# A change to a kernel

A Trainium2 kernel in Tile for eight cores. Each change is traced through the code before it is run; then its result is given, and at the end why.

## The inputs

From the reference program:

~~~python
D_MODEL = 1024
BATCH = 1
SEQ = 1024
DEPTH = 1
CHUNK = 64
N_META = 16
Q_BLOCK = 128
D_MIX = D_MODEL
FOX_HEADS = 8
FOX_HEAD_DIM = 64
FOX_WIDTH = FOX_HEADS * FOX_HEAD_DIM
HG_HEADS = 4
HG_EXPAND = 128
HG_HEAD_V = (D_MIX - FOX_WIDTH) // HG_HEADS
HG_K = HG_HEADS * HG_EXPAND
HG_V = HG_HEADS * HG_HEAD_V
D_FF = -(-8 * D_MODEL // (3 * 256)) * 256
EPS = 1e-6
MASK_VALUE = -1e30
LOG_F_MIN = -30.0
IN_SIZES = (FOX_WIDTH, FOX_WIDTH, FOX_WIDTH, FOX_HEADS, HG_K, HG_K, HG_V, HG_V)
IN_COLS = sum(IN_SIZES)
kernel_name = "hymba_fox_hgrn2_hybrid_trunk"
_drawn_inputs = setup_float32
def setup_float32(seed: int = 0) -> dict:
    key = jax.random.key(0)
    ks = jax.random.split(key, 14)
    nrm = lambda k, shape, s: jax.random.normal(k, shape, jnp.float32) * s
    return {
        "x": nrm(ks[0], (BATCH, SEQ, D_MODEL), 1.0),
        "meta": nrm(ks[1], (N_META, D_MODEL), 1.0),
        "norm_mix_w": 1.0 + nrm(ks[2], (DEPTH, D_MODEL), 0.02),
        "w_in": nrm(ks[3], (DEPTH, D_MODEL, IN_COLS), D_MODEL ** -0.5),
        "fox_f_bias": 2.0 + nrm(ks[4], (DEPTH, FOX_HEADS), 0.5),
        "hgrn_lb_raw": nrm(ks[5], (DEPTH, HG_K), 1.0),
        "hgrn_norm_w": 1.0 + nrm(ks[6], (DEPTH, HG_HEAD_V), 0.02),
        "w_out": nrm(ks[7], (DEPTH, D_MIX, D_MODEL), D_MIX ** -0.5),
        "norm_ffn_w": 1.0 + nrm(ks[8], (DEPTH, D_MODEL), 0.02),
        "w_ffn_gate": nrm(ks[9], (DEPTH, D_MODEL, D_FF), D_MODEL ** -0.5),
        "w_ffn_up": nrm(ks[10], (DEPTH, D_MODEL, D_FF), D_MODEL ** -0.5),
        "w_ffn_down": nrm(ks[11], (DEPTH, D_FF, D_MODEL), D_FF ** -0.5),
        "norm_final_w": 1.0 + nrm(ks[12], (D_MODEL,), 0.02),
    }
def setup_float32(seed=0):
    import zlib
    import numpy as np
    out = dict(_drawn_inputs(seed))
    spreads = {}
    factors = {'meta': 3.198,
     'norm_mix_w': 3.728,
     'hgrn_norm_w': 6.38,
     'norm_ffn_w': 12.284,
     'norm_final_w': 8.34}
    for name, (base, spread) in spreads.items():
        noise = np.random.default_rng([zlib.crc32(name.encode()), seed]).standard_normal(out[name].shape)
        drawn = base * np.exp(spread * noise) if base else spread * noise
        out[name] = __import__('jax').numpy.asarray(drawn.astype(out[name].dtype))
    for name, factor in factors.items():
        out[name] = (out[name] * factor).astype(out[name].dtype)
    return out
def setup_inputs():
    return {k: jnp.asarray(v).astype(jnp.bfloat16) for k, v in setup_float32(0).items()}
~~~

## The kernel

This version passes the check below. Parts that the changes do not touch are left out, as marked.

~~~python
import numpy as np
import ml_dtypes
from contextlib import ExitStack
import concourse.bass as bass
from concourse import mybir
from concourse.kernels.custom_comms import mesh
from concourse.replica_groups import CoreAddress, get_dma_mask_from_physical, logical_to_physical_core_id
F32 = mybir.dt.float32
BF = mybir.dt.bfloat16
U16 = mybir.dt.uint16
ALU = mybir.AluOpType
ACT = mybir.ActivationFunctionType
AX = mybir.AxisListType.X
GROUPS = [list(range(8))]
L = 1024
M = 16
T = L + M
D = 1024
DT = 8
FF = 2816
FT = 22
EPS = 1e-6
def input_shard_spec():
    return {}
# ... lines 25 to 43 left out
def kernel(tc, ins, outs):
    nc = tc.nc
    x, meta, out = ins["x"], ins["meta"], outs[0]
    w_in, w_out = ins["w_in"], ins["w_out"]
    wg, wu, wd = ins["w_ffn_gate"], ins["w_ffn_up"], ins["w_ffn_down"]
    PE, DVE, SC, PO, SP = nc.tensor, nc.vector, nc.scalar, nc.gpsimd, nc.sync
    cb_np, cf_np, cm_np = _consts()
# ... lines 51 to 54 left out
    with es:
# ... lines 56 to 58 left out
        BANKS = {"pr": 2, "s": 2, "sm": 1, "acc": 2, "oh": 1}
        def bank(tag, shape=None, dt=F32):
            return pspool.tile([128, 512] if shape is None else shape, dt, name="b_" + tag, tag=tag, bufs=BANKS[tag])
        cb = const.tile([128, 512], BF, name="cb")
        cf = const.tile([128, 393], F32, name="cf")
        cm = const.tile([128, 512], U16, name="cm")
# ... lines 65 to 70 left out
        xin = [phx.tile([128, D], BF, name=f"xin{i}") for i in range(8)]
        xm = phx.tile([16, D], BF, name="xm")
        nw8 = const.tile([8, 128], BF, name="nw8")
        def load_x(i):
            SP.dma_start(out=xin[i][:], in_=x[0, i * 128:(i + 1) * 128, :])
        load_x(0)
        SP.dma_start(out=cb[:, 0:128], in_=cb_d[:, 0:128])
        SP.dma_start(out=xm[:], in_=meta[:, :])
        load_x(1)
        load_x(2)
        SP.dma_start(out=nw8[:], in_=ins["norm_mix_w"][0, :].rearrange("(t p) -> t p", p=128))
# ... lines 82 to 85 left out
        nwm = const.tile([128, DT], BF, name="nwm")
        fb_b = const.tile([128, 1], BF, name="fb_b")
        hnw_b = const.tile([128, 1], BF, name="hnw_b")
        hnw = const.tile([128, 1], F32, name="hnw")
        nf8 = const.tile([8, 128], BF, name="nf8")
        nfT = const.tile([128, DT], F32, name="nfT")
        nn8 = const.tile([8, 128], BF, name="nn8")
        nnT = const.tile([128, DT], F32, name="nnT")
        c_one = const.tile([128, 1], F32, name="c_one")
        c_eps = const.tile([128, 1], F32, name="c_eps")
        c_mh = const.tile([128, 1], F32, name="c_mh")
# ... lines 97 to 99 left out
        c_40 = const.tile([128, 1], F32, name="c_40")
        DVE.memset(c_40[:], 40.0)
        warm = const.tile([128, 512], BF, name="warm")
# ... lines 103 to 108 left out
        xT = ph1.tile([128, DT, T], BF, name="xT")
        wview = lambda c, n: w_in[0, :, bass.ds(c, n)].rearrange("(t p) c -> p t c", p=128)
        w_vf = ph1.tile([128, DT, 72], BF, name="w_vf")
        w_qk, w_hf, w_hi, w_hq, w_hg = (ph1.tile([128, DT, 128], BF, name=n) for n in ("w_qk", "w_hf", "w_hi", "w_hq", "w_hg"))
        SP.dma_start(out=w_vf[:, :, 0:64], in_=wview(pid * 64 + 1024, 64))
        SP.dma_start(out=w_vf[:, :, 64:72], in_=wview(1536, 8))
        for i in range(4, 8):
            load_x(i)
        SP.dma_start(out=w_hf[:], in_=wview(hh * 128 + 2056, 128))
        SP.dma_start(out=fb_b[:], in_=ins["fox_f_bias"][0:1, bass.ds(pid, 1)].partition_broadcast(128))
        SP.dma_start(out=w_qk[:, :, 0:64], in_=wview(pid * 64, 64))
        SP.dma_start(out=w_qk[:, :, 64:128], in_=wview(pid * 64 + 512, 64))
        SP.dma_start(out=cf[:], in_=cf_d[:, :])
        SP.dma_start(out=cb[:, 128:512], in_=cb_d[:, 128:512])
        SP.dma_start(out=w_hi[:], in_=wview(hh * 128 + 2568, 128))
        SP.dma_start(out=w_hq[:], in_=wview(hh * 128 + 1544, 128))
        SP.dma_start(out=w_hg[:], in_=wview(hh * 128 + 3080, 128))
        SP.dma_start(out=cm[:], in_=cm_d[:, :])
        SP.dma_start(out=hnw_b[:], in_=ins["hgrn_norm_w"][0, :].unsqueeze(1))
        SP.dma_start(out=nf8[:], in_=ins["norm_ffn_w"][0, :].rearrange("(t p) -> t p", p=128))
        SP.dma_start(out=nn8[:], in_=ins["norm_final_w"][:].rearrange("(t p) -> t p", p=128))
        wof = keep.tile([128, 4, D], BF, name="wof", tag="wof")
        woh = keep.tile([128, 4, D], BF, name="woh")
        xown = keep.tile([128, D], BF, name="xown")
        FC = [(i * 512, min(512, FF - i * 512)) for i in range(6)]
        wg_t, wu_t = [], []
        def after(dma, ins):
            tc.add_manual_dep(dma.ins, ins.ins.name, mybir.DependencyInfo(mybir.DependencyClass.Sync, mybir.DependencyReason.DATA), reason="load order")
        def load_gu(pool, i, gates=(None, None)):
            o, n = FC[i]
            for nm, src, lst, gate in (("wg", wg, wg_t, gates[0]), ("wu", wu, wu_t, gates[1])):
                a = pool.tile([128, DT, n], BF, name=f"{nm}{i}", tag=f"{nm}{i}")
                dma = SP.dma_start(out=a[:], in_=src[0, :, o:o + n].rearrange("(t p) c -> p t c", p=128))
                if gate is not None:
                    after(dma, gate)
                lst.append(a)
        SP.dma_start(out=wof[:], in_=w_out[0, 0:512, :].rearrange("(h p) c -> p h c", p=128))
        SP.dma_start(out=woh[:], in_=w_out[0, 512:1024, :].rearrange("(h p) c -> p h c", p=128))
        SP.dma_start(out=xown[:], in_=x[0, bass.ds(pid * 128, 128), :])
        load_gu(keep, 0)
        wg_t.append(keep.tile([128, DT, 512], BF, name="wg1", tag="wg1"))
        wu_t.append(keep.tile([128, DT, 512], BF, name="wu1", tag="wu1"))
        gu_view = lambda w_, i: w_[0, :, i * 512:(i + 1) * 512].rearrange("(t p) c -> p t c", p=128)
        qa = ph2.tile([128, T], BF, name="qa")
        ka = ph2.tile([128, T], BF, name="ka")
        va = ph2.tile([128, 9, 65], BF, name="va")
        c3 = ph2.tile([128, 9, 128], BF, name="c3")
        one_w = ph2.tile([128, 512], F32, name="one_w")
        Ac = ph2.tile([128, 4, 128], BF, name="Ac")
        ho = keep.tile([128, 8, 128], BF, name="ho")
        DVE.memset(ka[64:96, :], 0.0)
        PO.memset(ka[96:128, :], 1.0)
        PO.memset(qa[64:96, :], 1.0)
        DVE.memset(qa[96:128, :], 0.0)
        PO.memset(c3[:], 0.0)
        PO.memset(one_w[:], 1.0)
        PO.memset(va[:, :, 64:65], 1.0)
        PO.memset(Ac[:], 0.0)
        PO.memset(ho[:], 0.0)
        ss = const.tile([128, 9], F32, name="ss")
        rstd = const.tile([128, 9], F32, name="rstd")
        DVE.memset(ss[:], 1.0)
        sq = phx.tile([128, D], BF, name="sq")
        def fold(eng, w_, n):
            return eng.tensor_tensor(out=w_[:, :, 0:n], in0=w_[:, :, 0:n], in1=nwm[:].unsqueeze(2).to_broadcast([128, DT, n]), op=ALU.mult)
        wp = bank("oh")
        def keep_warm(n):
            PE.matmul(wp[:, 0:8], lhsT=warm[:, 0:128], rhs=warm[:, bass.ds(half * 4, 8)], start=True, stop=True)
            for _ in range(n):
                PE.matmul(wp[:], lhsT=warm[:, 0:128], rhs=warm[:], start=True, stop=True)
        E_ = mybir.EngineType
        HN = 528
        own = bass.ds(half * 512, 512)
        own4 = bass.ds(half * 4, 4)
        f32t = lambda name, *sh: ph2.tile([128, *sh], F32, name=name)
        bft = lambda name, *sh: ph2.tile([128, *sh], BF, name=name)
        ch = lambda a, c: a.rearrange("p (n c) -> p n c", c=c)
        rsx = f32t("rsx", T)
        ffz, t9, lfz, lsum = (f32t(n, 9) for n in ("ffz", "t9", "lfz", "lsum"))
# ... lines 188 to 192 left out
        def spread(dst, blocks, n):
            for j, b in enumerate(blocks):
                for r_ in (rh, rlo):
                    PE.matmul(dst[:, j * 128:j * 128 + n], lhsT=r_[:, b:b + 1].to_broadcast([128, 128]), rhs=ident[:, 0:n], start=r_ is rh, stop=r_ is rlo)
        def gram_ss(i):
            pgm = bank("sm")
            for d in range(DT):
                PE.matmul(pgm[:, 0:128], lhsT=xT[:, d, i * 128:(i + 1) * 128], rhs=xT[:, d, i * 128:(i + 1) * 128], start=d == 0, stop=d == DT - 1)
            return pgm
        def gram_diag(i, pgm):
            sqd = phx.tile([128, 128], BF, name="sqd")
            DVE.scalar_tensor_tensor(out=sqd[:], in0=pgm[:, 0:128], scalar=1.0 / D, in1=ident, op0=ALU.mult, op1=ALU.mult, accum_out=ss[:, i:i + 1])
        pvv = [bank("s") for _ in range(2)]
        def vf(b):
            n = 128 if b < 8 else 16
            o = (b % 5) * 80
            for d in range(DT):
                PE.matmul(pvv[b // 5][0:n, o:o + 72], lhsT=xT[:, d, b * 128:b * 128 + n], rhs=w_vf[:, d, :], start=d == 0, stop=d == DT - 1)
        vfs = {4: (0,), 5: (8,), 6: (1,), 7: (2, 3, 4, 5, 6)}
        for k, i in enumerate((0, 8, 1, 2, 3, 4, 5, 6, 7)):
            src = xin[i] if i < 8 else xm
            n = 128 if i < 8 else 16
            tp = bank("acc" if k % 2 else "pr", [128, DT, 128], BF)
            for d in range(DT):
                PE.transpose(tp[:, d, 0:n], src[:, d * 128:(d + 1) * 128], ident[0:n, 0:n])
# ... lines 218 to 224 left out
            if i == 3:
                sq2 = phx.tile([128, D], BF, name="sq2")
# ... lines 227 to 229 left out
            if i == 1:
                pnw = bank("sm", [128, DT], BF)
                PE.transpose(pnw[:], nw8[:], ident[0:8, 0:8])
                DVE.tensor_copy(out=nwm[:], in_=pnw[:])
                fold(PO, w_vf, 72)
                for w_ in (w_qk, w_hi, w_hq, w_hg):
                    fold(PO, w_, 128)
        vf(7)
        SC.activation(out=rstd[:], in_=ss[:], func=ACT.Ln, bias=c_eps[:])
# ... lines 239 to 241 left out
        for nm, l_ in (("wg", wg_t), ("wu", wu_t)):
            l_.append(ph3x.tile([128, DT, 512], BF, name=nm + "2"))
        wg_t.append(ph3x.tile([128, DT, 512], BF, name="wg3"))
        fold(DVE, w_hf, 128)
        rh, rlo = bft("rh", 9), bft("rlo", 9)
        DVE.tensor_copy(out=rh[:], in_=rstd[:])
        DVE.tensor_tensor(out=rlo[:], in0=rstd[:], in1=rh[:], op=ALU.subtract)
        rst4 = f32t("rst4", 4)
        def proj(ps, w_, cols, ds_=range(DT)):
            for d in ds_:
                PE.matmul(ps, lhsT=w_[:, d, :], rhs=xT[:, d, cols], start=d == 0, stop=d == DT - 1)
        px = [bank("acc"), bank("acc"), bank("oh")]
        spread(px[0], range(4), 128)
        spread(px[1], range(4, 8), 128)
# ... lines 256 to 258 left out
        for (g0, g1, n), v in zip(vgrp, pvv):
            o = (g0 + 1) % 9
            DVE.tensor_tensor(out=ffz[0:n, o:o + g1 - g0], in0=v[:, :, bass.ds(64 + pid, 1)].squeeze(2), in1=rstd[0:n, g0:g1], op=ALU.mult)
        DVE.tensor_scalar(out=ffz[:], in0=ffz[:], scalar1=fb_b[:], scalar2=None, op0=ALU.add)
        DVE.scalar_tensor_tensor(out=t9[:], in0=ffz[:], scalar=-1.0, in1=ffz[:], op0=ALU.mult, op1=ALU.min)
        SC.activation(out=t9[:], in_=t9[:], func=ACT.Exp)
# ... lines 265 to 268 left out
        DVE.tensor_copy(out=rst4[:], in_=rstd[:, own4])
        for (g0, g1, n), v in zip(vgrp, pvv):
            DVE.tensor_tensor(out=va[0:n, g0:g1, 0:64], in0=v[:, :, 0:64], in1=rstd[0:n, g0:g1].unsqueeze(2).to_broadcast([n, g1 - g0, 64]), op=ALU.mult)
        for n, cs in ((128, slice(1, 9)), (16, slice(0, 1))):
            DVE.scalar_tensor_tensor(out=lfz[0:n, cs], in0=ffz[0:n, cs], scalar=0.0, in1=t9[0:n, cs], op0=ALU.min, op1=ALU.subtract)
        DVE.tensor_tensor_scan(out=lsum[:], data0=one_w[:, 0:9], data1=lfz[:], initial=0.0, op0=ALU.mult, op1=ALU.add)
        z_f, L_f, bcs = f32t("z_f", HN), f32t("L_f", HN), f32t("bcs", HN)
        pf1, pf2 = bank("pr"), bank("sm")
        proj(pf1[:], w_hf, own)
        proj(pf2[:, 0:16], w_hf, slice(L, T))
        DVE.tensor_tensor(out=z_f[:, 0:512], in0=pf1[:], in1=rsx[:, own], op=ALU.mult)
        DVE.tensor_tensor(out=z_f[:, 512:528], in0=pf2[:, 0:16], in1=rsx[:, L:T], op=ALU.mult)
        DVE.tensor_scalar(out=z_f[:], in0=z_f[:], scalar1=-30.0, scalar2=None, op0=ALU.max)
        SC.activation(out=L_f[:], in_=z_f[:], func=ACT.Exp, scale=-1.0)
        SC.activation(out=L_f[:], in_=L_f[:], func=ACT.Ln, bias=c_one[:])
        def qk_evict(pq, c0, n):
            if c0 < L:
                DVE.scalar_tensor_tensor(out=qa[0:64, c0:c0 + n], in0=pq[0:64, 0:n], scalar=0.125, in1=rsx[0:64, c0:c0 + n], op0=ALU.mult, op1=ALU.mult)
            DVE.tensor_tensor(out=ka[0:64, c0:c0 + n], in0=pq[64:128, 0:n], in1=rsx[64:128, c0:c0 + n], op=ALU.mult)
        def crow(tag, c0, blocks):
            pc = bank(tag)
            for i, b in enumerate(blocks):
                PE.matmul(pc[:, i * 128:(i + 1) * 128], lhsT=c3[:, b, :], rhs=ident, start=True, stop=True)
            n = 512 if c0 < L else 16
            SC.copy(out=ka[64:67, c0:c0 + n], in_=pc[64:67, 0:n])
# ... lines 294 to 296 left out
        pq0 = bank("pr")
        proj(pq0[:], w_qk, slice(0, 512))
        pqm = bank("acc")
        proj(pqm[:, 0:16], w_qk, slice(L, T))
        r1 = f32t("r1", 9)
        ca, cb_, cc_ = (c3[:, :, 64 + i:65 + i].squeeze(2) for i in range(3))
        DVE.tensor_scalar(out=ca, in0=cp[:, 0:9], scalar1=-1.0, scalar2=None, op0=ALU.mult)
        DVE.scalar_tensor_tensor(out=r1[:], in0=cp[:, 0:9], scalar=-1.0, in1=ca, op0=ALU.mult, op1=ALU.subtract)
        DVE.tensor_copy(out=cb_, in_=r1[:])
        DVE.tensor_tensor(out=cc_, in0=r1[:], in1=cb_, op=ALU.subtract)
        crow("sm", 0, (1, 2, 3, 4))
        crow("acc", L, (0,))
        crow("oh", 512, (5, 6, 7, 8))
        SC.preload_act_table_set("exp_and_others")
        pq1 = bank("s")
        proj(pq1[:], w_qk, slice(512, 1024))
        qk_evict(pq0, 0, 512)
        qk_evict(pqm, L, 16)
        DVE.tensor_tensor_scan(out=bcs[:, 512:528], data0=one_w[:, 0:16], data1=L_f[:, 512:528], initial=0.0, op0=ALU.mult, op1=ALU.subtract)
        DVE.tensor_tensor_scan(out=bcs[:, 0:512], data0=one_w[:], data1=L_f[:, 0:512], initial=0.0, op0=ALU.mult, op1=ALU.subtract)
        PO.tensor_tensor(out=z_f[:, 1:512], in0=z_f[:, 1:512], in1=bcs[:, 0:511], op=ALU.add)
        PO.tensor_tensor(out=z_f[:, 513:528], in0=z_f[:, 513:528], in1=bcs[:, 512:527], op=ALU.add)
        de, ds = f32t("de", HN), f32t("ds", 512)
        bv, kv = ch(bcs[:, 0:512], 128), ch(z_f[:, 0:512], 128)
        de_i = PO.tensor_tensor(out=ch(de[:, 0:512], 128), in0=bv[:, :, 127:128].to_broadcast([128, 4, 128]), in1=kv, op=ALU.subtract)
        PO.tensor_tensor(out=de[:, 512:528], in0=bcs[:, 527:528].to_broadcast([128, 16]), in1=z_f[:, 512:528], op=ALU.subtract)
        ms2 = ExitStack()
        ms2.enter_context(tc.issue_after(de_i.ins))
        dds = {}
        for h in (64, 32, 16, 8, 4):
            dd = f32t(f"d{h}", 512)
            bl, kl, dl = (ch(a, 2 * h) for a in (bcs[:, 0:512], z_f[:, 0:512], dd[:]))
            ref = bl[:, :, h - 1:h].to_broadcast([128, 256 // h, h])
            PO.tensor_tensor(out=dl[:, :, 0:h], in0=ref, in1=kl[:, :, 0:h], op=ALU.subtract)
            PO.tensor_tensor(out=dl[:, :, h:], in0=bl[:, :, h:], in1=ref, op=ALU.subtract)
            dds[h] = dd
        dds["q"], dds["k"] = f32t("d4q", 512), f32t("d4k", 512)
        ref = ch(bcs[:, 0:512], 4)[:, :, 1:2].to_broadcast([128, 128, 4])
        PO.tensor_tensor(out=ch(dds["q"][:], 4), in0=ch(bcs[:, 0:512], 4), in1=ref, op=ALU.subtract)
        PO.tensor_tensor(out=ch(dds["k"][:], 4), in0=ref, in1=ch(z_f[:, 0:512], 4), op=ALU.subtract)
        PO.tensor_tensor(out=ch(ds[:, 128:512], 128), in0=bv[:, 1:4, :], in1=bv[:, 0:3, 127:128].to_broadcast([128, 3, 128]), op=ALU.subtract)
        PO.tensor_copy(out=ds[:, 0:128], in_=bcs[:, 0:128])
        ms2.close()
        mx, mxb, nmx = f32t("mx", 8), f32t("mxb", 8), f32t("nmx", 8)
        def p1_tile(j, c):
            nk = min(512, (j + 1) * 128 - c * 512)
            diag = (j + 1) * 128 - c * 512 <= 512
            pS = bank("pr")
            PE.matmul(pS[:, 0:nk], lhsT=qa[:, j * 128:(j + 1) * 128], rhs=ka[:, c * 512:c * 512 + nk], start=True, stop=not diag)
            if diag:
                PE.matmul(pS[:, nk - 128:nk], lhsT=ident, rhs=mk1, start=False, stop=True)
            DVE.tensor_reduce(out=(mx if c == j // 4 else mxb)[:, j:j + 1], in_=pS[:, 0:nk], axis=AX, op=ALU.max)
        def p1_meta(grp):
            pm = bank("sm")
            for i in range(4):
                j = grp * 4 + i
                PE.matmul(pm[:, i * 16:(i + 1) * 16], lhsT=qa[:, j * 128:(j + 1) * 128], rhs=ka[:, L:T], start=True, stop=True)
            g = nmx[:, grp * 4:grp * 4 + 4]
            DVE.tensor_reduce(out=g, in_=ch(pm[:, 0:64], 16), axis=AX, op=ALU.max)
            DVE.tensor_scalar(out=g, in0=g, scalar1=-1.0, scalar2=None, op0=ALU.mult)
        def p1_max(grp):
            g = slice(grp * 4, grp * 4 + 4)
            if grp:
                DVE.scalar_tensor_tensor(out=nmx[:, g], in0=mxb[:, g], scalar=-1.0, in1=nmx[:, g], op0=ALU.mult, op1=ALU.min)
            DVE.scalar_tensor_tensor(out=c3[:, g, 96:97].squeeze(2), in0=mx[:, g], scalar=-1.0, in1=nmx[:, g], op0=ALU.mult, op1=ALU.min)
        def p1_rows(grp):
            pmr = bank("sm")
            for i in range(4):
                PE.matmul(pmr[:, i * 128:(i + 1) * 128], lhsT=c3[:, grp * 4 + i, :], rhs=ident, start=True, stop=True)
            SC.copy(out=qa[96:97, grp * 512:(grp + 1) * 512], in_=pmr[96:97, :])
        fo = keep.tile([128, 8, 64], BF, name="fo")
        pos, pts = {}, {}
        def p2_scores(grp, kb):
            q0 = grp * 512
            pS = bank("s")
            pt = ph2.tile([128, 512], BF, name="pt", tag="pt", bufs=4)
            pts[grp, kb] = pt
            if kb < 0:
                PE.matmul(pS[0:16, :], lhsT=ka[:, L:T], rhs=qa[:, q0:q0 + 512], start=True, stop=True)
                SC.activation(out=pt[0:16, :], in_=pS[0:16, :], func=ACT.Exp)
                return
            lo = max(0, kb * 128 - q0)
            n = 512 - lo
            diag = kb * 128 >= q0
            PE.matmul(pS[:, 0:n], lhsT=ka[:, kb * 128:(kb + 1) * 128], rhs=qa[:, q0 + lo:q0 + 512], start=True, stop=not diag)
            if diag:
                PE.matmul(pS[:, 0:128], lhsT=ident, rhs=mk2, start=False, stop=True)
            SC.activation(out=pt[:, 0:n], in_=pS[:, 0:n], func=ACT.Exp)
        def p2_values(grp, kb):
            pt = pts[grp, kb]
            if kb < 0:
                pos[grp] = bank("acc", [128, 4, 65])
            po = pos[grp]
            n = 16 if kb < 0 else 128
            lo = 0 if kb < 0 else max(0, kb * 128 - grp * 512)
            for j in range(lo // 128, 4):
                PE.matmul(po[:, j, :], lhsT=pt[0:n, j * 128 - lo:(j + 1) * 128 - lo], rhs=va[0:n, kb % 9, :],
                          start=kb < 0 and j == 0, stop=kb == grp * 4 + 3 and j == 3, skip_group_check=True)
        def p2_out(grp):
            po = pos[grp]
            rl = ph2.tile([128, 4], F32, name="rl", tag="rl", bufs=2)
            DVE.reciprocal(out=rl[:], in_=po[:, :, 64:65].squeeze(2))
            return DVE.tensor_tensor(out=fo[:, grp * 4:grp * 4 + 4, :], in0=po[:, :, 0:64], in1=rl[:].unsqueeze(2).to_broadcast([128, 4, 64]), op=ALU.mult)
        vh, vm = bft("vh", 4, 128), ph2.tile([16, 128], BF, name="vm")
        kd = bft("kd", HN)
        bends = bv[:, :, 127:128].squeeze(2)
        dcol, ebe = f32t("dcol", 4), f32t("ebe", 4)
        kdT, kmT = bft("kdT", 4, 128), ph2.tile([16, 128], BF, name="kmT")
        CSC = 0.5 * 128.0 ** -0.5
        zq, thq, zg, thg, q_b, g_b = (bft(n, 512) for n in ("zq", "thq", "zg", "thg", "q_b", "g_b"))
        Xs = {h: bft(f"X{h}", 512) for h in (64, 32, 16, 8, 4, "q", "k")}
        eb, ql, qf = bft("eb", 512), bft("ql", 512), bft("qf", 512)
        lev = lambda h: SC.activation(out=Xs[h][:], in_=dds[h][:], func=ACT.Exp)
        srecv = keep.tile([128, 12, 128], BF, name="srecv")
        sown, s0f, sf, sb = bft("sown", 128), f32t("s0f", 128), f32t("sf", 4, 128), bft("sb", 3, 128)
        bm = lambda i: cm[:, i * 128:(i + 1) * 128].unsqueeze(1).to_broadcast([128, 4, 128])
        def scale_q(h):
            xv, qv = ch(Xs[h][:], 2 * h)[:, :, h:], ch(q_b[:], 2 * h)[:, :, h:]
            DVE.tensor_tensor(out=xv, in0=xv, in1=qv, op=ALU.mult)
        def gram(lk, rq):
            pA = bank("pr", [128, 4, 128])
            for c in range(4):
                PE.matmul(pA[:, c, :], lhsT=lk[:, c * 128:(c + 1) * 128], rhs=rq[:, c * 128:(c + 1) * 128], start=True, stop=True)
            return pA
        def fill(h):
            pA = gram(Xs["k"], Xs["q"]) if h == 2 else gram(Xs[h], Xs[h])
            DVE.copy_predicated(out=Ac[:], mask=bm((16, 8, 4, 2).index(h)), data=pA[:])
        def coarse(pA, h):
            for c in range(4):
                for k in range(64 // h):
                    o = k * 2 * h
                    PE.matmul(pA[o:o + h, c, o + h:o + 2 * h], lhsT=Xs[h][:, c * 128 + o:c * 128 + o + h], rhs=Xs[h][:, c * 128 + o + h:c * 128 + o + 2 * h],
                              start=False, stop=False, skip_group_check=True)
        SC.activation(out=ebe[:], in_=bends, func=ACT.Exp)
        SC.activation(out=kd[:], in_=de[:], func=ACT.Exp)
        p1_meta(0)
        p1_tile(0, 0)
        pvm = bank("acc")
        for d in range(DT):
            PE.matmul(pvm[0:16, 0:128], lhsT=xT[:, d, L:T], rhs=w_hi[:, d, :], start=d == 0, stop=d == DT - 1)
        p1_tile(1, 0)
        qk_evict(pq1, 512, 512)
        SC.activation(out=vm[:], in_=pvm[0:16, 0:128], func=ACT.Copy, scale=rstd[0:16, 8:9])
        ph_v = bank("acc")
        def hi(j):
            for d in range(DT):
                PE.matmul(ph_v[:, j * 128:(j + 1) * 128], lhsT=xT[:, d, bass.ds(half * 512 + j * 128, 128)], rhs=w_hi[:, d, :], start=d == 0, stop=d == DT - 1)
        hi(0)
        p1_tile(2, 0)
        hi(1)
        p1_tile(3, 0)
        p1_max(0)
        hi(2)
        hi(3)
        for j in range(4):
            SC.activation(out=vh[:, j, :], in_=ph_v[:, j * 128:(j + 1) * 128], func=ACT.Copy, scale=rst4[:, j:j + 1])
        lev(64)
        p1_tile(4, 0)
        p1_rows(0)
        phq = bank("acc")
        hq = lambda a, b: proj(phq[:], w_hq, own, range(a, b))
        hq(0, 2)
        tpk = bank("oh", [128, 8, 128], BF)
        PE.transpose(tpk[0:16, 4, :], kd[:, 512:528], ident)
        for b in range(4):
            PE.transpose(tpk[:, b, :], kd[:, b * 128:(b + 1) * 128], ident)
        SC.copy(out=kdT[:], in_=tpk[:, 0:4, :])
        SC.copy(out=kmT[:], in_=tpk[0:16, 4, :])
        p1_tile(5, 0)
        DVE.tensor_tensor(out=dcol[:, 1:4], in0=bends[:, 1:4], in1=bends[:, 0:3], op=ALU.subtract)
        DVE.tensor_copy(out=dcol[:, 0:1], in_=bends[:, 0:1])
        SC.activation(out=dcol[:], in_=dcol[:], func=ACT.Exp)
        hq(2, 5)
        p1_tile(6, 0)
        hq(5, 8)
        DVE.tensor_tensor(out=zq[:], in0=phq[:], in1=rsx[:, own], op=ALU.mult)
        lev(32)
        lev(16)
        SC.activation(out=thq[:], in_=zq[:], func=ACT.Tanh, scale=0.5)
        pst0 = bank("sm", [128, 4, 128])
        PE.matmul(pst0[:, 0, :], lhsT=kmT[:], rhs=vm[:], start=True, stop=True)
        pst = bank("oh", [128, 4, 128])
        for b in range(4):
            PE.matmul(pst[:, b, :], lhsT=kdT[:, b, :], rhs=vh[:, b, :], start=True, stop=True)
        p1_tile(7, 0)
        p2_scores(0, -1)
        DVE.tensor_copy(out=s0f[:], in_=pst0[:, 0, :])
        DVE.tensor_copy(out=sf[:, 0, :], in_=pst[:, 0, :])
        p2_scores(0, 0)
        p1_meta(1)
        p1_tile(4, 1)
        lev(8)
        DVE.scalar_tensor_tensor(out=q_b[:], in0=thq[:], scalar=1.0, in1=zq[:], op0=ALU.add, op1=ALU.mult)
        phg = bank("acc")
        hg = lambda a, b: proj(phg[:], w_hg, own, range(a, b))
        hg(0, 2)
        p1_tile(5, 1)
        for h in (64, 32, 16):
            scale_q(h)
        def sf_step(c):
            return DVE.scalar_tensor_tensor(out=sf[:, c, :], in0=sf[:, c - 1, :], scalar=dcol[:, c:c + 1], in1=pst[:, c, :], op0=ALU.mult, op1=ALU.add)
        sf_step(1)
        p2_values(0, -1)
        p2_scores(0, 1)
        lev(4)
        p1_tile(6, 1)
        sf_step(2)
        p2_values(0, 0)
        hg(2, 4)
        p1_tile(7, 1)
        p2_scores(0, 2)
        lev("q")
        p1_max(1)
        sf3_i = sf_step(3)
        sown_i = DVE.scalar_tensor_tensor(out=sown[:], in0=s0f[:], scalar=ebe[:, 3:4], in1=sf[:, 3, :], op0=ALU.mult, op1=ALU.add)
        PO.tensor_copy(out=srecv[:, 8:12, :], in_=s0f[:].unsqueeze(1).to_broadcast([128, 4, 128]))
        mesh.tile_mesh_allgather_device(tc, srecv[:, 0:8, :], sown[:], "R p f -> S p R f", replica_groups=GROUPS, stream="state")
        SP.dma_start(out=wg_t[1][:], in_=gu_view(wg, 1))
        after(SP.dma_start(out=wu_t[1][:], in_=gu_view(wu, 1)), sf3_i)
        after(SP.dma_start(out=wg_t[2][:], in_=gu_view(wg, 2)), sown_i)
        PO.tensor_copy(out=sb[:], in_=sf[:, 0:3, :])
        pA = bank("pr", [128, 4, 128])
        PE.matmul(pA[:].rearrange("p a b -> p (a b)"), lhsT=warm[:, 0:128], rhs=warm[:], start=True, stop=False, skip_group_check=True)
        for h in (64, 32, 16):
            coarse(pA, h)
        DVE.tensor_copy(out=Ac[:], in_=pA[:])
        p2_values(0, 1)
        p2_scores(0, 3)
        lev("k")
        for h in (8, 4):
            scale_q(h)
        p1_rows(1)
        hg(4, 6)
        fill(8)
        p2_values(0, 2)
        SC.activation(out=eb[:], in_=ds[:], func=ACT.Exp)
        p2_scores(1, -1)
        fill(4)
        DVE.tensor_tensor(out=Xs["q"][:], in0=Xs["q"][:], in1=q_b[:], op=ALU.mult)
        hg(6, 8)
        p2_scores(1, 0)
        DVE.tensor_tensor(out=ql[:], in0=eb[:], in1=q_b[:], op=ALU.mult)
        for c in range(1, 4):
            DVE.tensor_scalar(out=qf[:, c * 128:(c + 1) * 128], in0=ql[:, c * 128:(c + 1) * 128], scalar1=ebe[:, c - 1:c], scalar2=None, op0=ALU.mult)
        fill(2)
        p2_values(0, 3)
        p2_out(0)
        p2_values(1, -1)
        p2_scores(1, 1)
        DVE.tensor_tensor(out=zg[:], in0=phg[:], in1=rsx[:, own], op=ALU.mult)
        DVE.tensor_scalar(out=hnw[:], in0=hnw_b[:], scalar1=0.5 * CSC, scalar2=None, op0=ALU.mult)
        SC.activation(out=thg[:], in_=zg[:], func=ACT.Tanh, scale=0.5)
        p2_values(1, 0)
        poh = bank("oh")
        ssel = srecv[:, bass.ds(hh + 8 - half * 8, 1), :].squeeze(1)
        for c in range(4):
            cs = slice(c * 128, (c + 1) * 128)
            PE.matmul(poh[:, cs], lhsT=vh[:, c, :], rhs=Ac[:, c, :], start=c == 0, stop=False, skip_group_check=True)
        for c in range(1, 4):
            cs = slice(c * 128, (c + 1) * 128)
            PE.matmul(poh[:, cs], lhsT=sb[:, c - 1, :], rhs=ql[:, cs], start=False, stop=False, skip_group_check=True)
        for c in range(4):
            cs = slice(c * 128, (c + 1) * 128)
            PE.matmul(poh[:, cs], lhsT=ssel, rhs=(qf if c else ql)[:, cs], start=False, stop=c == 3, skip_group_check=True)
        o2, og, ms4, rn4 = bft("o2", 512), bft("og", 512), f32t("ms4", 4), bft("rn4", 4)
        SC.activation(out=o2[:], in_=poh[:], func=ACT.Square, scale=CSC * 128 ** -0.5)
        DVE.scalar_tensor_tensor(out=g_b[:], in0=thg[:], scalar=1.0, in1=zg[:], op0=ALU.add, op1=ALU.mult)
        DVE.scalar_tensor_tensor(out=og[:], in0=poh[:], scalar=hnw[:], in1=g_b[:], op0=ALU.mult, op1=ALU.mult)
        p2_scores(1, 2)
        p2_values(1, 1)
        p2_scores(1, 3)
        pn = bank("sm")
        for c in range(4):
            PE.matmul(pn[:, c:c + 1], lhsT=o2[:, c * 128:(c + 1) * 128], rhs=ones_b[:, 0:1], start=True, stop=True)
        DVE.tensor_scalar(out=ms4[:], in0=pn[:, 0:4], scalar1=EPS, scalar2=None, op0=ALU.add)
        PO.tensor_tensor(out=rn4[:], in0=ms4[:], in1=c_mh[:].to_broadcast([128, 4]), op=ALU.pow)
        p2_values(1, 2)
        p2_scores(1, 4)
        p2_values(1, 3)
        p2_scores(1, 5)
        p2_values(1, 4)
        pr4 = bank("sm")
        for c in range(4):
            PE.matmul(pr4[:, c * 128:(c + 1) * 128], lhsT=rn4[:, c:c + 1].to_broadcast([128, 128]), rhs=ident, start=True, stop=True)
        ho_i = DVE.tensor_tensor(out=ho[:, own4, :].rearrange("p a b -> p (a b)"), in0=og[:], in1=pr4[:], op=ALU.mult)
        hr = keep.tile([128, 8, 128], BF, name="hr")
        mesh.tile_mesh_alltoall_device(tc, hr[:], ho[:], replica_groups=GROUPS, stream="hgrn")
        p2_scores(1, 6)
        after(SP.dma_start(out=wu_t[2][:], in_=gu_view(wu, 2)), ho_i)
        p2_values(1, 5)
        p2_scores(1, 7)
        SC.preload_act_table_set("natural_log_exp_and_others")
        tpn = bank("sm", [128, 16], BF)
        PE.transpose(tpn[:, 0:8], nf8[:], ident[0:8, 0:8])
        PE.transpose(tpn[:, 8:16], nn8[:], ident[0:8, 0:8])
        DVE.tensor_copy(out=nfT[:], in_=tpn[:, 0:8])
        DVE.tensor_copy(out=nnT[:], in_=tpn[:, 8:16])
        for kb in (6, 7):
            p2_values(1, kb)
        fo_i = p2_out(1)
        fr = keep.tile([128, 8, 64], BF, name="fr")
        mesh.tile_mesh_alltoall_device(tc, fr[:], fo[:], replica_groups=GROUPS, stream="fox")
        after(SP.dma_start(out=wg_t[3][:, 0:4, :], in_=gu_view(wg, 3)[:, 0:4, :]), fo_i)
        ph = [bank("oh", [128, 4, 128]), bank("acc", [128, 4, 128])]
        fb = lambda c, d: slice((c * 4 + d) * 128, (c * 4 + d + 1) * 128)
        for c in range(2):
            for d in range(4):
                PE.matmul(ph[c][:, d, :], lhsT=xown[:, fb(c, d)], rhs=ident, start=d == 0, stop=False, skip_group_check=True)
        for c in range(2):
            for d in range(4):
                for h in range(4):
                    PE.matmul(ph[c][:, d, :], lhsT=woh[:, h, fb(c, d)], rhs=hr[:, bass.ds(half * 4 + h, 1), :].squeeze(1), start=False, stop=False, skip_group_check=True)
        frp = keep.tile([128, 4, 128], BF, name="frp")
        tpf = bank("sm", [128, 4, 128], BF)
        for j in range(4):
            PE.transpose(tpf[:, j, :], fr[:, 2 * j:2 * j + 2, :].rearrange("p a b -> p (a b)"), ident)
        DVE.tensor_copy(out=frp[:], in_=tpf[:])
        for c in range(2):
            for d in range(4):
                for h in range(4):
                    PE.matmul(ph[c][:, d, :], lhsT=wof[:, h, fb(c, d)], rhs=frp[:, h, :], start=False, stop=d == 3 and h == 3, skip_group_check=True)
        p1.close()
        ph3a = es.enter_context(tc.sbuf_pool(name="ph3a", bufs=1, side="right"))
        p2.close()
        ph3 = es.enter_context(tc.sbuf_pool(name="ph3", bufs=1))
        after(SP.dma_start(out=wg_t[3][:, 4:8, :], in_=gu_view(wg, 3)[:, 4:8, :]), fo_i)
        wu_t.append(ph3a.tile([128, DT, 512], BF, name="wu3"))
        after(SP.dma_start(out=wu_t[3][:], in_=gu_view(wu, 3)), fo_i)
        for i, pool in ((4, ph3), (5, ph3a)):
            load_gu(pool, i, (fo_i, fo_i))
        wd_t = []
        for i in range(6):
            n = min(4, FT - i * 4)
            w_ = ph3.tile([128, n, D], BF, name=f"wd{i}") if i < 4 else keep.tile([128, n, D], BF, name=f"wd{i}", tag=("wg0", "wu0")[i - 4])
            wd_t.append(w_)
        uT, hh_, sqT = (ph3.tile([128, DT, 128], BF, name=n) for n in ("uT", "hh_", "sqT"))
        rsl, rsb = (ph3.tile([128, 128], F32, name=n) for n in ("rsl", "rsb"))
        nfb = lambda d0, n: nfT[:, d0:d0 + n].unsqueeze(2).to_broadcast([128, n, 128])
        gu = ph3.tile([128, FT, 128], BF, name="gu")
        DVE.tensor_tensor(out=uT[:, 0:4, :], in0=ph[0][:], in1=nfb(0, 4), op=ALU.mult)
        SC.activation(out=sqT[:, 0:4, :], in_=ph[0][:], func=ACT.Square, scale=D ** -0.5)
        DVE.tensor_tensor(out=uT[:, 4:6, :], in0=ph[1][:, 0:2, :], in1=nfb(4, 2), op=ALU.mult)
        for d in (6, 7):
            SC.activation(out=uT[:, d, :], in_=ph[1][:, d - 4, :], func=ACT.Copy, scale=nfT[:, d:d + 1])
        SC.activation(out=sqT[:, 4:8, :], in_=ph[1][:], func=ACT.Square, scale=D ** -0.5)
        rsb4 = rsb[:].unsqueeze(1).to_broadcast([128, 4, 128])
        pb = bank("sm")
        for i, (o, n) in enumerate(FC):
            nt = n // 128
            pgu = [(wg_t[i], bank("pr", [128, 4, 128])), (wu_t[i], bank("s", [128, 4, 128]))]
            for half_d in ((range(4), range(4, 8)) if i == 0 else (range(8),)):
                for w_, p_ in pgu:
                    for f in range(nt):
                        for d in half_d:
                            PE.matmul(p_[:, f, :], lhsT=w_[:, d, f * 128:(f + 1) * 128], rhs=uT[:, d, :], start=d == 0 and f == 0, stop=d == DT - 1 and f == nt - 1, skip_group_check=True)
                if i == 0 and half_d[0]:
                    for d in range(DT):
                        PE.matmul(pb[:, 0:128], lhsT=ones_b, rhs=sqT[:, d, :], start=d == 0, stop=d == DT - 1)
                    SC.activation(out=rsl[:], in_=pb[:, 0:128], func=ACT.Ln, bias=c_eps[:])
                    SC.activation(out=rsb[:], in_=rsl[:], func=ACT.Exp, scale=-0.5)
                    SC.preload_act_table_set("silu_and_others")
            pg, pu = pgu[0][1], pgu[1][1]
            gn = ph3.tile([128, 4, 128], F32, name="gn", tag="gn", bufs=2)
            sg = ph3.tile([128, 4, 128], BF, name="sg", tag="sg", bufs=2)
            sr = ph3.tile([128, 4, 128], F32, name="sr", tag="sr", bufs=2)
            DVE.tensor_tensor(out=gn[:, 0:nt, :], in0=pg[:, 0:nt, :], in1=rsb4[:, 0:nt, :], op=ALU.mult)
            SC.activation(out=sg[:, 0:nt, :], in_=gn[:, 0:nt, :], func=ACT.Silu)
            DVE.tensor_tensor(out=sr[:, 0:nt, :], in0=sg[:, 0:nt, :], in1=rsb4[:, 0:nt, :], op=ALU.mult)
            DVE.tensor_tensor(out=gu[:, i * 4:i * 4 + nt, :], in0=pu[:, 0:nt, :], in1=sr[:, 0:nt, :], op=ALU.mult)
            if i == 0:
                for c in range(2):
                    SC.copy(out=hh_[:, c * 4:c * 4 + 4, :], in_=ph[c][:])
        SC.preload_act_table_set("natural_log_exp_and_others")
        for i, w_ in enumerate(wd_t):
            n = min(4, FT - i * 4)
            SP.dma_start(out=w_[:], in_=wd[0, i * 512:i * 512 + n * 128, :].rearrange("(t p) c -> p t c", p=128))
        ya = ph3.tile([128, 7, D], BF, name="ya")
        PO.memset(ya[:], 0.0)
        hnT, sqF = (ph3.tile([128, DT, 128], BF, name=n) for n in ("hnT", "sqF"))
        rs2 = ph3.tile([128, 1], F32, name="rs2")
        yos = [ph3.tile([128, D], BF, name=f"yo{k}") for k in range(2)]
        TA = 72
        PART = (slice(0, TA), slice(TA, 128))
        SPLIT = (((0, 4), (4, 8)), ((0, 4), (4, 7), (7, 8)))
        pds = [[bank(t, [128, 4, PART[k].stop - PART[k].start]) for t in ts] for k, ts in enumerate((("acc", "acc"), ("oh", "sm", "s")))]
        FL = 16
        def acc(k, d):
            b = [d < d1 for d0, d1 in SPLIT[k]].index(True)
            d0, d1 = SPLIT[k][b]
            return pds[k][b][:, d - d0, 0:PART[k].stop - PART[k].start], d == d1 - 1
        def down(k, f, d):
            p_, last = acc(k, d)
            PE.matmul(p_, lhsT=wd_t[f // 4][:, f % 4, d * 128:(d + 1) * 128], rhs=gu[:, f, PART[k]],
                      start=False, stop=f == FT - 1 and last, skip_group_check=True)
        def down_start(k):
            for d in range(DT):
                PE.matmul(acc(k, d)[0], lhsT=ident, rhs=hh_[:, d, PART[k]], start=d in [a for a, _ in SPLIT[k]], stop=False, skip_group_check=True)
        def evict(k, b, act=False):
            d0, d1 = SPLIT[k][b]
            hs = PART[k]
            n = hs.stop - hs.start
            p_ = pds[k][b][:, 0:d1 - d0, 0:n]
            SC.activation(out=sqF[:, d0:d1, hs], in_=p_, func=ACT.Square, scale=D ** -0.5)
            if act:
                SC.activation(out=hnT[:, d0, hs], in_=pds[k][b][:, 0, 0:n], func=ACT.Copy, scale=nnT[:, d0:d1])
            else:
                DVE.tensor_tensor(out=hnT[:, d0:d1, hs], in0=p_, in1=nnT[:, d0:d1].unsqueeze(2).to_broadcast([128, d1 - d0, n]), op=ALU.mult)
        def turn(k, tpo, pst, d0, d1):
            n = PART[k].stop - PART[k].start
            for d in range(d0, d1):
                PE.matmul(pst[0:n, 0:1], lhsT=sqF[:, d, PART[k]], rhs=ones_b[:, 0:1], start=d == 0, stop=d == DT - 1)
            for d in range(d0, d1):
                PE.transpose(tpo[d // 5][0:n, d % 5, :], hnT[:, d, PART[k]], ident)
        def norm(k, tpo, pst):
            n = PART[k].stop - PART[k].start
            SC.activation(out=rs2[0:n, :], in_=pst[0:n, 0:1], func=ACT.Ln, bias=c_eps[0:n, :])
            SC.activation(out=rs2[0:n, :], in_=rs2[0:n, :], func=ACT.Exp, scale=-0.5)
            y2 = yos[k][0:n, :].rearrange("p (a b) -> p a b", b=128)
            DVE.tensor_scalar(out=y2[:, 0:5, :], in0=tpo[0][0:n, :, :], scalar1=rs2[0:n, :], scalar2=None, op0=ALU.mult)
            SC.activation(out=y2[:, 5:8, :], in_=tpo[1][0:n, 0:3, :], func=ACT.Copy, scale=rs2[0:n, :])
# ... lines 717 to 749 left out
        for b, (d0, d1) in enumerate(SPLIT[1]):
            for d in range(d0, d1):
                for f in range(2, FT):
                    down(1, f, d)
                if d == 1:
                    pst = bank("acc")
                    turn(0, tpo, pst, 0, DT)
                    norm(0, tpo, pst)
                    send(0)
                    tpo = [bank("pr", [128, 5, 128], BF) for _ in range(2)]
                    pst = bank("acc")
                if d == 6:
                    turn(1, tpo, pst, 0, 4)
# ... lines 763 to 769 left out
~~~

## The check

Each version is built for the chip and then run in the instruction-level simulator with its race detector on. The run must end, and the outputs must be finite and agree with the reference within bounds. A version can fail by a data race, a semaphore race, a deadlock, NaN or inf, wrong values, a read of memory that it has not written, or a refusal by the build. The simulator fills memory that was never written with NaN and refuses most reads of bytes that still belong to an earlier tile. Tile gives a tile its slot at its first write; tiles of one tag take their slots in the order in which the code first writes them, while other ready work may be reordered; a deadlock over slots is found when the kernel is built. The race detector takes semaphore waits and drains, with what follows from them, as order. Queue order serves between TensorE's matmuls and transposes, except in the row-tile case below; on another engine it does not order a compute instruction's write after an earlier compute instruction's read, whatever the distance. It also counts as data races, when nothing orders them, two engines on one PSUM bank and 32-partition quadrant, reads included; two matmuls from different row tiles of one tiling mode into one bank and quadrant; and two Pool instructions in which different Q7 cores both read or both write the same 16 partitions, the cores being counted from each operand's start partition. A wait on an engine's compute instruction covers its earlier compute instructions. Most reads of SBUF or PSUM bytes last written under another tensor's name are refused, padding included.

## Change 1, to the kernel above

~~~diff
--- before.py
+++ after.py
@@ -410,9 +410,9 @@
         srecv = keep.tile([128, 12, 128], BF, name="srecv")
         sown, s0f, sf, sb = bft("sown", 128), f32t("s0f", 128), f32t("sf", 4, 128), bft("sb", 3, 128)
         bm = lambda i: cm[:, i * 128:(i + 1) * 128].unsqueeze(1).to_broadcast([128, 4, 128])
-        def scale_q(h):
+        def scale_q(h, eng=DVE):
             xv, qv = ch(Xs[h][:], 2 * h)[:, :, h:], ch(q_b[:], 2 * h)[:, :, h:]
-            DVE.tensor_tensor(out=xv, in0=xv, in1=qv, op=ALU.mult)
+            eng.tensor_tensor(out=xv, in0=xv, in1=qv, op=ALU.mult)
         def gram(lk, rq):
             pA = bank("pr", [128, 4, 128])
             for c in range(4):
@@ -450,63 +450,66 @@
         hi(3)
         for j in range(4):
             SC.activation(out=vh[:, j, :], in_=ph_v[:, j * 128:(j + 1) * 128], func=ACT.Copy, scale=rst4[:, j:j + 1])
-        lev(64)
         p1_tile(4, 0)
+        p1_tile(5, 0)
         p1_rows(0)
         phq = bank("acc")
         hq = lambda a, b: proj(phq[:], w_hq, own, range(a, b))
-        hq(0, 2)
+        hq(0, 1)
+        p1_tile(6, 0)
+        hq(1, 2)
         tpk = bank("oh", [128, 8, 128], BF)
         PE.transpose(tpk[0:16, 4, :], kd[:, 512:528], ident)
         for b in range(4):
             PE.transpose(tpk[:, b, :], kd[:, b * 128:(b + 1) * 128], ident)
         SC.copy(out=kdT[:], in_=tpk[:, 0:4, :])
         SC.copy(out=kmT[:], in_=tpk[0:16, 4, :])
-        p1_tile(5, 0)
+        lev(64)
+        p1_tile(7, 0)
         DVE.tensor_tensor(out=dcol[:, 1:4], in0=bends[:, 1:4], in1=bends[:, 0:3], op=ALU.subtract)
         DVE.tensor_copy(out=dcol[:, 0:1], in_=bends[:, 0:1])
         SC.activation(out=dcol[:], in_=dcol[:], func=ACT.Exp)
-        hq(2, 5)
-        p1_tile(6, 0)
-        hq(5, 8)
+        hq(2, 3)
+        p1_meta(1)
+        p1_tile(4, 1)
+        p1_tile(5, 1)
+        p2_scores(0, -1)
+        hq(3, 4)
+        p1_tile(6, 1)
+        p1_tile(7, 1)
+        lev(32)
+        hq(4, 8)
+        lev(16)
+        p1_max(1)
         DVE.tensor_tensor(out=zq[:], in0=phq[:], in1=rsx[:, own], op=ALU.mult)
-        lev(32)
-        lev(16)
         SC.activation(out=thq[:], in_=zq[:], func=ACT.Tanh, scale=0.5)
         pst0 = bank("sm", [128, 4, 128])
         PE.matmul(pst0[:, 0, :], lhsT=kmT[:], rhs=vm[:], start=True, stop=True)
         pst = bank("oh", [128, 4, 128])
         for b in range(4):
             PE.matmul(pst[:, b, :], lhsT=kdT[:, b, :], rhs=vh[:, b, :], start=True, stop=True)
-        p1_tile(7, 0)
-        p2_scores(0, -1)
         DVE.tensor_copy(out=s0f[:], in_=pst0[:, 0, :])
         DVE.tensor_copy(out=sf[:, 0, :], in_=pst[:, 0, :])
         p2_scores(0, 0)
-        p1_meta(1)
-        p1_tile(4, 1)
-        lev(8)
-        DVE.scalar_tensor_tensor(out=q_b[:], in0=thq[:], scalar=1.0, in1=zq[:], op0=ALU.add, op1=ALU.mult)
-        phg = bank("acc")
-        hg = lambda a, b: proj(phg[:], w_hg, own, range(a, b))
-        hg(0, 2)
-        p1_tile(5, 1)
-        for h in (64, 32, 16):
-            scale_q(h)
         def sf_step(c):
             return DVE.scalar_tensor_tensor(out=sf[:, c, :], in0=sf[:, c - 1, :], scalar=dcol[:, c:c + 1], in1=pst[:, c, :], op0=ALU.mult, op1=ALU.add)
         sf_step(1)
+        lev(8)
         p2_values(0, -1)
         p2_scores(0, 1)
+        p1_rows(1)
+        DVE.scalar_tensor_tensor(out=q_b[:], in0=thq[:], scalar=1.0, in1=zq[:], op0=ALU.add, op1=ALU.mult)
+        for h in (64, 32, 16):
+            scale_q(h)
+        phg = bank("acc")
+        hg = lambda a, b: proj(phg[:], w_hg, own, range(a, b))
+        p2_values(0, 0)
+        p2_scores(0, 2)
         lev(4)
-        p1_tile(6, 1)
+        for h in (8, 4):
+            scale_q(h, PO)
+        hg(0, 2)
         sf_step(2)
-        p2_values(0, 0)
-        hg(2, 4)
-        p1_tile(7, 1)
-        p2_scores(0, 2)
-        lev("q")
-        p1_max(1)
         sf3_i = sf_step(3)
         sown_i = DVE.scalar_tensor_tensor(out=sown[:], in0=s0f[:], scalar=ebe[:, 3:4], in1=sf[:, 3, :], op0=ALU.mult, op1=ALU.add)
         PO.tensor_copy(out=srecv[:, 8:12, :], in_=s0f[:].unsqueeze(1).to_broadcast([128, 4, 128]))
@@ -514,39 +517,39 @@
         SP.dma_start(out=wg_t[1][:], in_=gu_view(wg, 1))
         after(SP.dma_start(out=wu_t[1][:], in_=gu_view(wu, 1)), sf3_i)
         after(SP.dma_start(out=wg_t[2][:], in_=gu_view(wg, 2)), sown_i)
-        PO.tensor_copy(out=sb[:], in_=sf[:, 0:3, :])
+        p2_values(0, 1)
+        p2_scores(0, 3)
         pA = bank("pr", [128, 4, 128])
         PE.matmul(pA[:].rearrange("p a b -> p (a b)"), lhsT=warm[:, 0:128], rhs=warm[:], start=True, stop=False, skip_group_check=True)
         for h in (64, 32, 16):
             coarse(pA, h)
+        lev("q")
         DVE.tensor_copy(out=Ac[:], in_=pA[:])
-        p2_values(0, 1)
-        p2_scores(0, 3)
+        PO.tensor_copy(out=sb[:], in_=sf[:, 0:3, :])
+        p2_values(0, 2)
+        p2_values(0, 3)
+        p2_scores(1, -1)
+        p2_out(0)
+        hg(2, 4)
+        fill(8)
         lev("k")
-        for h in (8, 4):
-            scale_q(h)
-        p1_rows(1)
-        hg(4, 6)
-        fill(8)
-        p2_values(0, 2)
+        p2_scores(1, 0)
+        p2_values(1, -1)
         SC.activation(out=eb[:], in_=ds[:], func=ACT.Exp)
-        p2_scores(1, -1)
         fill(4)
         DVE.tensor_tensor(out=Xs["q"][:], in0=Xs["q"][:], in1=q_b[:], op=ALU.mult)
-        hg(6, 8)
-        p2_scores(1, 0)
+        hg(4, 8)
         DVE.tensor_tensor(out=ql[:], in0=eb[:], in1=q_b[:], op=ALU.mult)
+        fill(2)
         for c in range(1, 4):
             DVE.tensor_scalar(out=qf[:, c * 128:(c + 1) * 128], in0=ql[:, c * 128:(c + 1) * 128], scalar1=ebe[:, c - 1:c], scalar2=None, op0=ALU.mult)
-        fill(2)
-        p2_values(0, 3)
-        p2_out(0)
-        p2_values(1, -1)
         p2_scores(1, 1)
+        p2_values(1, 0)
         DVE.tensor_tensor(out=zg[:], in0=phg[:], in1=rsx[:, own], op=ALU.mult)
         DVE.tensor_scalar(out=hnw[:], in0=hnw_b[:], scalar1=0.5 * CSC, scalar2=None, op0=ALU.mult)
         SC.activation(out=thg[:], in_=zg[:], func=ACT.Tanh, scale=0.5)
-        p2_values(1, 0)
+        p2_scores(1, 2)
+        p2_values(1, 1)
         poh = bank("oh")
         ssel = srecv[:, bass.ds(hh + 8 - half * 8, 1), :].squeeze(1)
         for c in range(4):
@@ -562,8 +565,6 @@
         SC.activation(out=o2[:], in_=poh[:], func=ACT.Square, scale=CSC * 128 ** -0.5)
         DVE.scalar_tensor_tensor(out=g_b[:], in0=thg[:], scalar=1.0, in1=zg[:], op0=ALU.add, op1=ALU.mult)
         DVE.scalar_tensor_tensor(out=og[:], in0=poh[:], scalar=hnw[:], in1=g_b[:], op0=ALU.mult, op1=ALU.mult)
-        p2_scores(1, 2)
-        p2_values(1, 1)
         p2_scores(1, 3)
         pn = bank("sm")
         for c in range(4):
@@ -582,7 +583,6 @@
         hr = keep.tile([128, 8, 128], BF, name="hr")
         mesh.tile_mesh_alltoall_device(tc, hr[:], ho[:], replica_groups=GROUPS, stream="hgrn")
         p2_scores(1, 6)
-        after(SP.dma_start(out=wu_t[2][:], in_=gu_view(wu, 2)), ho_i)
         p2_values(1, 5)
         p2_scores(1, 7)
         SC.preload_act_table_set("natural_log_exp_and_others")
@@ -596,6 +596,7 @@
         fo_i = p2_out(1)
         fr = keep.tile([128, 8, 64], BF, name="fr")
         mesh.tile_mesh_alltoall_device(tc, fr[:], fo[:], replica_groups=GROUPS, stream="fox")
+        after(SP.dma_start(out=wu_t[2][:], in_=gu_view(wu, 2)), fo_i)
         after(SP.dma_start(out=wg_t[3][:, 0:4, :], in_=gu_view(wg, 3)[:, 0:4, :]), fo_i)
         ph = [bank("oh", [128, 4, 128]), bank("acc", [128, 4, 128])]
         fb = lambda c, d: slice((c * 4 + d) * 128, (c * 4 + d + 1) * 128)
~~~

### Trace

1. The hunks in order.
 - `scale_q(h, eng=DVE)`: engine parameter; `Xs[h]`, `q_b`.
 - Hunk 2 front: `lev(64)` goes behind the `kmT` copy; `p1_tile(5..7, 0)` (tag `pr`) move up; `hq` is cut into (0,1), (1,2), (2,3), (3,4), (4,8) (tag `acc`).
 - Hunk 2 middle: `p1_meta(1)` (tag `sm`), `p1_tile(4..7, 1)`, `p2_scores(0, -1)` and `p1_max(1)` come before `zq`, `pst0` and `pst`.
 - Hunk 2 end: `p1_rows(1)` (tag `sm`) moves up; `phg` (tag `acc`) is first written after `p2_values(0, 0)`; `scale_q(8)` and `scale_q(4)` go to Pool; `sf_step(2)` moves down.
 - Hunk 3: the `sb` copy, `lev("q")`, `lev("k")`, the fills, `p2_out(0)`, the rest of `hg`, and `p2_scores`/`p2_values` are reordered.
 - Hunk 4: `p2_scores(1, 2)` and `p2_values(1, 1)` leave this place for one before `poh`.
 - Hunks 5 and 6: the `wu_t[2]` load is gated on `fo_i` in place of `ho_i`.

2. Pool operands. `eng.tensor_tensor(out=xv, in0=xv, in1=qv, op=ALU.mult)` with `PO` touches only `Xs` and `q_b`, both from `bft`, so SBUF bf16 on 128 partitions. For h=8 the view is [128, 32, 8] out of 16-wide blocks; for h=4 it is [128, 64, 4]. The Trainium skill's GPSIMD page rules out PSUM for that engine, and no operand is there. `fold(PO, ...)` is an instruction of the same kind, with a broadcast input. All operands start at partition 0, so core k works on its own 16 partitions in every operand, and the Q7 overlap rule finds nothing between these two calls. Output and first input are the same pattern, element by element. Legal.

3. Does each `scale_q` come after its inputs? The order is `lev(64)`, `lev(32)`, `lev(16)`, then `thq`, `lev(8)`, `q_b`, `scale_q` for 64, 32, 16, then `lev(4)`, then Pool for 8 and 4. Each `Xs[h]` is written whole by `lev(h)` before, and `q_b` whole by the DVE line just above the loop. Readers: `coarse` for 64, 32, 16 and `fill(8)`, `fill(4)`, all later in code. These are named tiles, so Tile draws the ACT-to-Pool and Pool-to-PE edges.

4. `Ac`. The coarse copy `DVE.tensor_copy(out=Ac[:], in_=pA[:])` precedes `fill(8)`, `fill(4)`, `fill(2)`. `fill(2)` reads `Xs["k"]` and `Xs["q"]`: `lev("q")` stands before the copy, `lev("k")` after `fill(8)`, and the multiply of `Xs["q"]` by `q_b` after `fill(4)`. All lie before `fill(2)`, and `poh` reads `Ac` last. The order of values is as before.

5. Projections. `proj` starts with d == 0 and stops with d == 7. `hq` covers 0, 1, 2, 3, then 4 to 7: each d once, before `zq`. `hg` covers 0–1, 2–3, 4–7, before `zg`. The matmuls interleaved between the parts go to other banks (`pr`, `sm`, `oh`, `s`, or the other `acc` slot), so no foreign `start` clears the partial sum's bits.

6. Fox maxima for rows 512 to 1023. Is `p1_max(1)` early for anything? It reads `mxb[:, 4:8]` from `p1_tile(4..7, 0)`, `mx[:, 4:8]` from `p1_tile(4..7, 1)`, and `nmx[:, 4:8]` from `p1_meta(1)`. In the new text the four c=0 tiles stand first, then the meta, then 4, 5 and 6, 7 of c=1, then `p1_max(1)`. All twelve columns are written. The tiles need `qa` and `ka` for columns 512 on: `qk_evict(pq1, 512, 512)` and the `crow` copies are ahead of them.

7. Could `p1_rows(1)` put the negated maximum into `qa[96:97, 512:1024]` while a first-pass tile still needs zeros there? The last reader of zero is `p1_tile(7, 1)`; `p1_rows(1)` comes later, after `p2_scores(0, 1)`. Tile keeps the write after the read. `p2_scores(1, -1)`, the first that needs the row filled, comes after. Similarly `p1_tile(5, 0)` ahead of `p1_rows(0)` reads columns 640–767, which that call does not write.

8. Tag `acc`, two slots. First writes: `pvm`, `ph_v`, `phq`, `pos[0]`, `phg`, `pos[1]`, `ph[1]`. `phq` takes a slot after `pvm` is read; `pos[0]` needs the `vh` copies or `zq`; `phg` needs the other of these. The old text had `phg` before `pos[0]`; now `p2_values(0, -1)` is first. Does `pos[1]` wait on something behind itself? `p2_values(0, 2)`, `(0, 3)` and `p2_out(0)` all precede `p2_values(1, -1)`, so `pos[0]` is free while `phg` stays open until `zg`. `hg(4, 8)` does not read `pos[1]`. `ph[1]` comes after `zg`. No cycle.

9. Tags `sm` and `oh`, one slot each. `sm`: `pm` of group 0, `pmr` 0, `pm` 1, `pst0`, `pmr` 1, `pn`. `pm` 1 ends at its DVE reduce; `pst0` ends at `s0f`, which precedes `p1_rows(1)`. `oh`: `tpk` ends at the two SC copies, `pst` ends at `sf_step(3)`, and `poh` follows much later. `sf_step` is defined above its first call, and steps 1, 2, 3 keep their order, each reading the former column block. Nothing in these chains reaches forward.

10. Tags `pr`, `s` and `pt`. Each `p1_tile` ends at its reduce, so two `pr` slots rotate; `pA` and the fills follow. `pt` has four slots: scores −1, 0, values −1, scores 1, values 0, scores 2, values 1, scores 3, values 2, 3; then scores (1,−1), (1,0), values −1, scores (1,1), values 0, scores (1,2), values 1, and in the unchanged part scores 3, values 2, scores 4. At most two or three are live. Every (group, kb) appears once, and `values` for kb −1 comes first in its group, carrying `start`.

11. The state path. `sown` reads `sf[:, 3, :]` and `s0f`, both done. `sb` is copied from `sf[:, 0:3, :]` after `sf_step(2)`, before the `poh` matmuls that read it; no one rewrites `sf`. Does Pool work ahead of the gather create a wait on another core? The two `scale_q` on Pool need only `lev` and `q_b`, which are local. The three streams keep their mutual order.

12. The `wu_t[2]` load. Its tile is the `ph3x` one appended earlier, and the DMA is now written after the fox exchange; `fo_i` is bound two statements above the new line. The first reader is the FFN round i = 2, later still. The `ph3x` opening is left out; its neighbours `wg2` and `wg3` are in that pool too, and no shape changes.

13. PSUM engine conflicts: no two live tiles share a bank, and within one tile Tile serializes same-bank pairs of two engines. The small-K matmuls (`pst0` with 16 rows, `p2_values` with kb −1) keep their instructions; `pmr` 1 follows `pst0` in `sm` only after the DVE read of `pst0`, which puts a wait between them.

14. Weighing. No moved read was found ahead of its writer, and no slot chain closes on itself. The riskiest new access is the early `p1_rows(1)` overwrite of `qa` row 96, closed by `p1_tile(7, 1)` and `p1_max(1)` standing before it; next is the swapped `pos[0]`/`phg` order, closed by `p2_out(0)` before `p2_values(1, -1)`. The remaining doubt lies in builder behaviour. The version is expected to pass.

Verdict before the run: it passes the check (chance of passing: 91 in 100).

### Result

The version passed the check.

## Why change 1 passed

A near version read memory that it had not written, or went out of bounds:

~~~text
concourse.bass_interp.WorkerFailure: Worker process crashed during simulation: 1 (exit code 1), 2 (exit code 1), 3 (exit code 1), 4 (exit code 1), 5 (exit code 1), 6 (exit code 1), 7 (exit code 1), 8 (exit code 1)
Worker 1 raised RuntimeError: Attempt to read data for sbuf tensor X4_607 (id: 103) accessed memory that's uninitialized
(The other workers' errors are in this exception's `raised`, and on stderr.)
~~~

From that version to this one:

~~~diff
--- before.py
+++ after.py
@@ -502,6 +502,4 @@
         for h in (64, 32, 16):
             scale_q(h)
-        for h in (8, 4):
-            scale_q(h, PO)
         phg = bank("acc")
         hg = lambda a, b: proj(phg[:], w_hg, own, range(a, b))
@@ -509,4 +507,6 @@
         p2_scores(0, 2)
         lev(4)
+        for h in (8, 4):
+            scale_q(h, PO)
         hg(0, 2)
         sf_step(2)
~~~

The place that could most easily have broken is the pair of `scale_q` calls moved to Pool. `scale_q` works in place: its output and first input are both a slice of `Xs[h]`, so it reads bytes that only `lev(h)` writes. In this version `lev(8)` stands before `p2_values(0, -1)`, and `lev(4)` stands directly above `for h in (8, 4): scale_q(h, PO)`, so both tiles are filled before Pool reads them.

The near version had that loop right after the loop for 64, 32 and 16, ahead of `lev(4)`. There `scale_q(4, PO)` read `Xs[4]` with no writer earlier in the code. The message names exactly that tile: "sbuf tensor X4_607 ... accessed memory that's uninitialized". `Xs[8]` was already written there, which fits the message naming X4.

The deciding rule is that dependencies follow the order in which the code writes accesses: a read takes its data from an earlier write, and a later `lev(4)` cannot serve it. The printed order and the message together show this.

On a chip. No chip run of this version is shown, and a pass in the simulator leaves that open.

The trace in hindsight. The forecast was right. Step 3 decided it: it lists `lev(4)` and "then Pool for 8 and 4", the very order the near version lacked. Step 14 ranks the `qa` row overwrite as riskiest instead, so the real weak point was checked but not singled out.

Step 10's "At most two or three are live" for `pt` stands: recounted in code order, at most two are live, for example kb 2 and 3 after `p2_scores(0, 3)`, and `p2_scores(1, -1)` comes after both values calls.

One count is false, in step 12: `fo_i` is bound three statements above the new `wu_t[2]` line, not two, since the `fr` tile and the fox exchange stand between. The conclusion holds, because the binding still comes first.

Step 12 rests partly on the left-out `ph3x` opening. The pass settles the doubts over slots and builder behaviour.

To carry over. When calls that update a tile in place are moved earlier or to another engine in a reordered schedule, check for each tile separately that the instruction filling it is still written above the call.
